# A change to a kernel

A Trainium2 kernel in Tile. Each change is traced through the code before it is run; then its result is given, and at the end why.

## The inputs

From the reference program:

~~~python
D_MODEL = 1024
BATCH = 1
SEQ = 512
DEPTH = 1
D_RNN = D_MODEL // 2
N_RNN_BLOCKS = 8
RNN_BLOCK = D_RNN // N_RNN_BLOCKS
CONV_WIDTH = 4
CONV_LEFT = 2
LRU_C = 8.0
N_ATTN_HEADS = 8
HEAD_DIM = 64
D_ATTN = N_ATTN_HEADS * HEAD_DIM
DILATED_PATTERNS = ((128, 1), (512, 4), (2048, 16))
Q_BLOCK = 128
N_BUCKETS = 32
MAX_DISTANCE = 1024
D_MIX = D_RNN + D_ATTN
D_IN = 2 * D_RNN + 3 * D_ATTN
D_FF = 4 * D_MODEL
EPS = 1e-6
NEG_INF = -1e30
kernel_name = "hybrid_rglru_dilated_attn_block"
_drawn_inputs = setup_inputs
def setup_inputs(seed: int = 0) -> dict:
    key = jax.random.key(seed)
    ks = jax.random.split(key, 24)
    f32 = jnp.float32
    def nrm(k, shape, s):
        return jax.random.normal(k, shape, f32) * s
    def gain(k, shape):
        return 1.0 + 0.02 * jax.random.normal(k, shape, f32)
    def lam(k):
        u = jax.random.uniform(k, (DEPTH, D_RNN), f32, minval=0.9, maxval=0.999)
        s = u ** (1.0 / LRU_C)
        return jnp.log(s) - jnp.log1p(-s)
    return {
        "x": jax.random.normal(ks[0], (BATCH, SEQ, D_MODEL), f32),
        "attn_norm_g": gain(ks[1], (DEPTH, D_MODEL)),
        "w_in": nrm(ks[2], (DEPTH, D_MODEL, D_IN), D_MODEL ** -0.5),
        "conv_w": nrm(ks[3], (DEPTH, CONV_WIDTH, D_RNN), CONV_WIDTH ** -0.5),
        "conv_b": nrm(ks[4], (DEPTH, D_RNN), 0.01),
        "lru_wa_fwd": nrm(ks[5], (DEPTH, N_RNN_BLOCKS, RNN_BLOCK, RNN_BLOCK), RNN_BLOCK ** -0.5),
        "lru_ba_fwd": nrm(ks[6], (DEPTH, D_RNN), 0.01),
        "lru_wx_fwd": nrm(ks[7], (DEPTH, N_RNN_BLOCKS, RNN_BLOCK, RNN_BLOCK), RNN_BLOCK ** -0.5),
        "lru_bx_fwd": nrm(ks[8], (DEPTH, D_RNN), 0.01),
        "lru_lam_fwd": lam(ks[9]),
        "lru_wa_bwd": nrm(ks[10], (DEPTH, N_RNN_BLOCKS, RNN_BLOCK, RNN_BLOCK), RNN_BLOCK ** -0.5),
        "lru_ba_bwd": nrm(ks[11], (DEPTH, D_RNN), 0.01),
        "lru_wx_bwd": nrm(ks[12], (DEPTH, N_RNN_BLOCKS, RNN_BLOCK, RNN_BLOCK), RNN_BLOCK ** -0.5),
        "lru_bx_bwd": nrm(ks[13], (DEPTH, D_RNN), 0.01),
        "lru_lam_bwd": lam(ks[14]),
        "rel_bias": nrm(ks[15], (N_BUCKETS, N_ATTN_HEADS), 0.5),
        "norm_rnn_g": gain(ks[16], (DEPTH, D_RNN)),
        "norm_attn_g": gain(ks[17], (DEPTH, D_ATTN)),
        "w_out": nrm(ks[18], (DEPTH, D_MIX, D_MODEL), D_MIX ** -0.5),
        "mlp_norm_g": gain(ks[19], (DEPTH, D_MODEL)),
        "w_up": nrm(ks[20], (DEPTH, D_MODEL, D_FF), D_MODEL ** -0.5),
        "w_down": nrm(ks[21], (DEPTH, D_FF, D_MODEL), D_FF ** -0.5),
        "final_norm_g": gain(ks[22], (D_MODEL,)),
    }
def setup_inputs(seed=0):
    import zlib
    import numpy as np
    out = dict(_drawn_inputs(seed))
    spreads = {}
    factors = {'lru_ba_fwd': 41.056,
     'lru_bx_fwd': 31.713,
     'lru_ba_bwd': 41.651,
     'lru_bx_bwd': 30.773,
     'norm_rnn_g': 74.933,
     'norm_attn_g': 79.315,
     'mlp_norm_g': 14.172,
     'final_norm_g': 22.615}
    for name, (base, spread) in spreads.items():
        noise = np.random.default_rng([zlib.crc32(name.encode()), seed]).standard_normal(out[name].shape)
        drawn = base * np.exp(spread * noise) if base else spread * noise
        out[name] = __import__('jax').numpy.asarray(drawn.astype(out[name].dtype))
    for name, factor in factors.items():
        out[name] = (out[name] * factor).astype(out[name].dtype)
    return out
~~~

## The kernel

This version passes the check below. Parts that the changes do not touch are left out, as marked.

~~~python
import math
from collections import deque
from contextlib import ExitStack
import numpy as np
import concourse.bass as bass
import concourse.tile as tile
from concourse import mybir
from concourse._compat import with_exitstack
from concourse.masks import make_identity
FT = mybir.dt.float32
FR = mybir.dt.float32r
AF = mybir.ActivationFunctionType
OP = mybir.AluOpType
P = 128
S = 512
D = 1024
KD = D // P
NH = 8
DH = 64
NBUCK = 32
MAXD = 1024
PATTERNS = ((128, 1), (512, 4), (2048, 16))
EPS = 1e-6
LRU_C = 8.0
NEG = -1e30
DFF = 4096
NF = DFF // P
HF = NF // 2
VEC = {}
_o = 0
for _n, _w in (("ag", 8), ("w0", 4), ("w1", 4), ("w2", 4), ("w3", 4), ("cb", 4),
               ("ba0", 4), ("bx0", 4), ("ba1", 4), ("bx1", 4), ("lam", 8),
               ("yg", 8), ("mg", 8)):
    VEC[_n] = _o
    _o += _w
NVEC = _o
def bias_onehot():
    rel = np.arange(-(S - 1), S)
    m = np.zeros(rel.shape, np.int64)
    for window, dil in PATTERNS:
        half = window // (2 * dil)
        m += (rel % dil == 0) & (np.abs(rel) <= half * dil)
    nb = NBUCK // 2
    me = nb // 2
    n = np.abs(rel)
    nf = np.maximum(n, 1).astype(np.float32)
    large = me + (np.log(nf / np.float32(me)) / np.float32(math.log(MAXD / me))
                  * np.float32(nb - me)).astype(np.int32)
    large = np.minimum(large, nb - 1)
    bucket = np.where(rel > 0, nb, 0) + np.where(n < me, n, large)
    oh = np.zeros((NBUCK + 1, 2 * S), np.float32)
    oh[NBUCK, :] = NEG
    idx = np.arange(rel.size)
    keep = m > 0
    oh[bucket[keep], idx[keep]] = 1.0
    oh[NBUCK, idx[keep]] = np.log(m[keep].astype(np.float64)).astype(np.float32)
    return oh
@with_exitstack
def hybrid_kernel(ctx: ExitStack, tc, xT, xn, w_in, w_v, w_out, w_up, w_dn, gates, vecs, rel, onehot, fg, out):
    nc = tc.nc
    consts = ctx.enter_context(tc.tile_pool(name="consts", bufs=1))
    big = ctx.enter_context(tc.tile_pool(name="big", bufs=1))
    stream = ctx.enter_context(tc.tile_pool(name="stream", bufs=3))
# ... lines 64 to 69 stand in the diff
    lastact = {}
    def queue_after(ins, key):
        for prev in lastact.get(key, []):
            tc.add_manual_dep(ins.ins if hasattr(ins, "ins") else ins, (prev.ins if hasattr(prev, "ins") else prev).name,
                              mybir.DependencyInfo(mybir.DependencyClass.NoSync, mybir.DependencyReason.DATA),
                              reason="one activation table at a time")
    def g_(name, dt=FT, shape=(P, S)):
        return work.tile(list(shape), dt, name=name, tag="g", bufs=NG)
    def small(name, w):
        return work.tile([P, w], FT, name=name, tag="sm%d" % w, bufs=8)
    def ps_(name, tag):
        return psum.tile([P, S], FT, name=name, tag=tag, bufs={"pj": 4, "gs": 2, "et": 2}[tag])
    def f(t):
        return t.bitcast(FT)
    vt = consts.tile([P, NVEC], FT, name="vt")
    nc.scalar.dma_start(vt, vecs)
    def vec(n, i):
        return vt[:, VEC[n] + i:VEC[n] + i + 1]
    ones = consts.tile([P, P], FT, name="ones")
    nc.vector.memset(ones, 1.0)
    epsb = consts.tile([P, 1], FT, name="epsb")
    nc.vector.memset(epsb, EPS)
    ident = consts.tile([P, P], FT, name="ident")
    make_identity(nc, ident)
    mhalf = consts.tile([P, 4], FT, name="mhalf")
    nc.gpsimd.memset(mhalf, -0.5)
    warm = consts.tile([P, 1], FT, name="warm")
    act(warm, epsb, AF.Exp)
    pwarm = ps_("pwarm", "et")
    for _ in range(6):
        nc.tensor.matmul(pwarm[:, :P], lhsT=ones, rhs=ones, start=True, stop=True)
    def softplus_consts():
        lam = vt[:, VEC["lam"]:VEC["lam"] + 8]
        e8 = small("e8", 8)
        stt(e8, lam, -1.0, lam, op0=OP.mult, op1=OP.max)
        act(e8, e8, AF.Exp, scale=-1.0)
        z = small("z8", 8)
        nc.vector.tensor_scalar(z, e8, 2.0, None, op0=OP.add)
        nc.vector.reciprocal(z, z)
        nc.vector.tensor_tensor(z, z, e8, op=OP.mult)
        z2 = small("z28", 8)
        nc.vector.tensor_tensor(z2, z, z, op=OP.mult)
        pl = small("pl8", 8)
        nc.vector.tensor_scalar(pl, z2, 1.0 / 19, None, op0=OP.mult)
        for c in (17, 15, 13, 11, 9, 7, 5, 3):
            stt(pl, pl, 1.0 / c, z2, op0=OP.add, op1=OP.mult)
        stt(pl, pl, 1.0, z, op0=OP.add, op1=OP.mult)
        sp = small("sp8", 8)
        nc.vector.tensor_scalar(sp, lam, -1.0, 0.0, op0=OP.mult, op1=OP.max)
        stt(sp, pl, 2.0, sp, op0=OP.mult, op1=OP.add)
        cneg = consts.tile([P, 8], FT, name="cneg")
        nc.vector.tensor_scalar(cneg, sp, -LRU_C, None, op0=OP.mult)
        chalf = consts.tile([P, 8], FT, name="chalf")
        nc.vector.tensor_scalar(chalf, sp, 0.5 * LRU_C, None, op0=OP.mult)
        return cneg, chalf
    cneg, chalf = softplus_consts()
    chunks = []
    for ct in range(8):
        chunks.append(w_in[ct])
    for kp in range(4):
        chunks.append(w_v[kp])
    for p in range(4):
        chunks.append(w_in[8 + p])
        chunks.append(w_in[12 + p])
    for h in range(2):
        for c in range(4):
            chunks.append(w_out[h, c])
    for h in range(2):
        for ff in range(HF):
            chunks.append(w_up[h * HF + ff])
        for n in range(2):
            for kk in range(HF // 2):
                chunks.append(w_dn[h, n, kk])
    C_V, C_QK, C_WO, C_UP = 8, 12, 20, 28
    raws, splits = {}, {}
    st = {"dma": 0, "cv": 0, "rc": 0}
    def emit_dma(i):
        r = stream.tile([P, 1024], FT, name="wraw", tag="wraw", bufs=3)
        nc.sync.dma_start(r, chunks[i])
        raws[i] = r
    def emit_conv(i):
        r = raws.pop(i)
# ... lines 152 to 163 stand in the diff
            emit_dma(st["dma"])
            st["dma"] += 1
        while st["cv"] < min(len(chunks), i + 4):
            emit_conv(st["cv"])
            st["cv"] += 1
    def mm3(o, a, b, first, last):
        nc.tensor.matmul(o, lhsT=a[0], rhs=b[0], start=first, stop=False)
        nc.tensor.matmul(o, lhsT=a[0], rhs=b[1], start=False, stop=False)
        nc.tensor.matmul(o, lhsT=a[1], rhs=b[0], start=False, stop=last)
    h_hi = big.tile([P, KD, S], FR, name="h_hi", tag="bigA")
    h_lo = big.tile([P, KD, S], FR, name="h_lo", tag="bigB")
    xs = [g_("xk") for _ in range(KD)]
    r0 = stream.tile([P, 1024], FT, name="wraw", tag="wraw", bufs=3)
    r1 = stream.tile([P, 1024], FT, name="wraw", tag="wraw", bufs=3)
    def ldx(k):
        nc.sync.dma_start(xs[k], xT[k])
    def ldw(r, c, lo, hi):
        nc.sync.dma_start(r[:, lo * P:hi * P], chunks[c][:, lo * P:hi * P])
    w0 = tuple(stream.tile([P, 1024], FR, name="w" + n, tag="w" + n, bufs=4) for n in ("hi", "lo"))
    w1 = tuple(stream.tile([P, 1024], FR, name="w" + n, tag="w" + n, bufs=4) for n in ("hi", "lo"))
    splits[0], splits[1] = w0, w1
    st["dma"] = 2
    st["cv"] = 2
    def cvw(w, r, lo, hi):
        sl = slice(lo * P, hi * P)
        act(w[0][:, sl], r[:, sl], AF.Copy)
        nc.vector.tensor_tensor(w[1][:, sl], r[:, sl], f(w[0])[:, sl], op=OP.subtract)
    def cvx(k):
        act(h_hi[:, k, :], xs[k], AF.Copy, scale=vec("ag", k))
        stt(h_lo[:, k, :], xs[k], vec("ag", k), f(h_hi)[:, k, :], op0=OP.mult, op1=OP.subtract)
    ssn_ = [consts.tile([P, 4], FT, name="ssn_%d" % n) for n in range(2)]
    def sumsq(tt, n):
        t = g_("xnat")
        nc.sync.dma_start(t, xn[tt, n])
        act(t, t, AF.Square, accum_out=ssn_[n][:, tt:tt + 1])
    ldx(0)
    ldw(r0, 0, 0, 2)
    ldw(r1, 1, 0, 2)
    ldx(1)
    ldw(r0, 0, 2, 4)
    ldx(2)
    ldw(r1, 1, 2, 4)
    ldx(3)
    ldw(r0, 0, 4, 8)
    ldx(4)
    ldw(r1, 1, 4, 8)
    ldx(5)
    ldx(6)
    ldx(7)
    cvx(0)
    cvw(w0, r0, 0, 2)
    cvw(w1, r1, 0, 2)
    cvx(1)
    cvw(w0, r0, 2, 4)
    cvx(2)
    cvw(w1, r1, 2, 4)
    cvx(3)
    cvw(w0, r0, 4, 8)
    cvx(4)
    cvw(w1, r1, 4, 8)
    cvx(5)
    cvx(6)
    cvx(7)
    for tt in range(4):
        for n in range(2):
            sumsq(tt, n)
    def hk(k):
        return (h_hi[:, k, :], h_lo[:, k, :])
    def wk(c, k):
        hi, lo = splits[c]
        return (hi[:, k * P:(k + 1) * P], lo[:, k * P:(k + 1) * P])
    pa, pb = ps_("pxr", "pj"), ps_("pxr", "pj")
    for k in range(KD):
        mm3(pa, wk(0, k), hk(k), k == 0, k == KD - 1)
        mm3(pb, wk(1, k), hk(k), k == 0, k == KD - 1)
    def fan(t, c, n, w):
        base = t[:, c:c + 1]
        return bass.AP(tensor=base.tensor, offset=base.offset, ap=[base.ap[0]] + ([[1, n]] if n > 1 else []) + [[0, w]])
    def rows_of(cols, tag):
        pr = ps_("prow", tag)
        for tt in range(4):
            nc.tensor.transpose(pr[:, tt * P:(tt + 1) * P], cols(tt), ident)
        return pr
    def rstd_cols(ssc, n):
        v = small("rv", 4)
        nc.vector.tensor_scalar(v, ssc, 1.0 / n, EPS, op0=OP.mult, op1=OP.add)
        r = consts.tile([P, 4], FT, name="rcol_%d" % st["rc"])
        st["rc"] += 1
        nc.gpsimd.tensor_tensor(r, v, mhalf, op=OP.pow)
        return r
    def row_tile(cols, tag):
        pr = rows_of(lambda tt: fan(cols, tt, 1, P), tag)
        r = g_("rrow")
        act(r, pr, AF.Copy)
        return r
    def col_sums(ss, tag):
        pc = ps_("pcs", tag)
        for tt in range(4):
            nc.tensor.matmul(pc[:, tt:tt + 1], lhsT=ss[:, tt * P:(tt + 1) * P], rhs=ones[:, 0:1], start=True, stop=True)
        return pc[:, 0:4]
    pump(1)
# ... lines 265 to 271 stand in the diff
    for i in range(2):
        nc.scalar.dma_start(oht[i], onehot[:, i * S:(i + 1) * S])
    nbd = dram.tile([NH, 2 * S], FT, name="nbd")
    def bias_prep():
        for i in range(2):
            pbz = ps_("pbias", "et")
            nc.tensor.matmul(pbz[0:NH, :], lhsT=relt, rhs=oht[i], start=True, stop=True)
            nbs = g_("nbs", shape=(NH, S))
            act(nbs, pbz[0:NH, :], AF.Copy, scale=-1.0)
            nc.scalar.dma_start(nbd[:, i * S:(i + 1) * S], nbs)
    tws = {}
    def load_tw(h):
        t = work.tile([P, 896], FT, name="tw", tag="tw", bufs=4)
        ap = bass.AP(tensor=nbd.tensor, offset=nbd.offset + h * 2 * S, ap=[[1, P], [1, 896]])
        nc.sync.dma_start(t, ap)
        tws[h] = t
    xc, xch, xcl, gt = {}, {}, {}, {}
    gwt, gact = {}, {}
    def gate_weights(t):
        raw = g_("gwr")
        nc.sync.dma_start(raw, gates[t])
        hi, lo = g_("gwh", FR), g_("gwl", FR)
        act(hi, raw, AF.Copy)
        nc.gpsimd.tensor_tensor(lo, raw, f(hi), op=OP.subtract)
        gwt[t] = (hi, lo)
    def conv(t, pp):
        xr = g_("xr")
        nc.vector.tensor_tensor(xr, pp, rstd, op=OP.mult)
        c = g_("xc")
        act(c, xr, AF.Identity, scale=vec("w2", t), bias=vec("cb", t))
        stt(c[:, 2:], xr[:, :S - 2], vec("w0", t), c[:, 2:], op0=OP.mult, op1=OP.add)
        stt(c[:, 1:], xr[:, :S - 1], vec("w1", t), c[:, 1:], op0=OP.mult, op1=OP.add)
        stt(c[:, :S - 1], xr[:, 1:], vec("w3", t), c[:, :S - 1], op0=OP.mult, op1=OP.add)
        h, l = g_("xch", FR), g_("xcl", FR)
# ... lines 306 to 322 stand in the diff
            r = gact[t, 2 * d]
            a = g_("la")
            i1 = act(a, r, AF.Exp, scale=cneg[:, d * 4 + t:d * 4 + t + 1])
            queue_after(i1, "sig")
            i2 = act(r, r, AF.Tanh, scale=chalf[:, d * 4 + t:d * 4 + t + 1])
            lastact.setdefault("exp", []).extend([i1, i2])
            lru_a[t, d] = a
    def lru_sqrt(t):
        for d in range(2):
            i1 = act(gact[t, 2 * d], gact[t, 2 * d], AF.Sqrt)
            queue_after(i1, "exp")
            lastact.setdefault("sqrt", []).append(i1)
    def lru_gelu(t):
# ... lines 336 to 357 stand in the diff
        q = g_("ysq")
        act(q, y, AF.Square)
        if half in ssy:
            nc.vector.tensor_tensor(ssy[half], ssy[half], q, op=OP.add)
        else:
            ssy[half] = q
    def y_split(k, y):
        hi, lo = g_("yh", FR), g_("yl", FR)
        act(hi, y, AF.Copy, scale=vec("yg", k))
# ... lines 367 to 468 stand in the diff
            mn = small("mn", 1)
            nc.vector.tensor_tensor_reduce(t, pss[e], tws[h][:, c0:c0 + S], 1.0, 3.0e38, OP.add, OP.min, mn)
            i1 = act(t, t, AF.Exp, scale=-1.0, bias=mn, accum_out=zs[p][:, 2 * qt + e:2 * qt + e + 1])
            queue_after(i1, "gelu")
            lastact.setdefault("att", []).append(i1)
            en[h].append(t)
        if qt == 3:
            del qs[p], ks[p], tws[2 * p], tws[2 * p + 1]
    def att_t(h, jt):
# ... lines 478 to 519 stand in the diff
        def mk(k):
            def run():
                if k == 0:
                    pump(c)
                    o["p"] = ps_("pqk", tag)
                mm3(o["p"], wk(c, k), hk(k), k == 0, k == KD - 1)
                if k == KD - 1:
                    (k_evac if is_k else q_evac)(p, o["p"])
# ... lines 528 to 534 stand in the diff
        return hi[:, sl], lo[:, sl]
    def wo_thunks(half, c2):
        c = C_WO + half * 4 + c2
        o = {}
        def mk(j, k):
            def run():
                if k == 0:
                    if j == 0:
                        pump(c)
                    o["p"] = ps_("pwo", "pj")
                mm3(o["p"], wok(c, j, k), ycat[half * 4 + k], k == 0, k == 3)
                if k == 3:
                    cc = 2 * c2 + j
# ... lines 548 to 579 stand in the diff
                x1[cc] = xt[:, cc, :]
# ... lines 581 to 602 stand in the diff
            pump(c)
            pw[cc] = ps_("pwo", tags[cc])
        mm3(pw[cc], wok(c, cc % 2, k), ycat[4 + k], k == 0, k == 3)
    def wo_evac(cc):
        t = g_("wot")
        nc.vector.tensor_tensor(t, pw[cc], rr[1], op=OP.mult)
# ... lines 609 to 623 stand in the diff
    fgt = [g_("fgt") for _ in range(2)]
    for n in range(2):
        nc.sync.dma_start(fgt[n], bass.AP(tensor=fg.tensor, offset=fg.offset + n * S, ap=[[0, P], [1, S]]))
    x1n, ssn = {}, {}
    for tt in range(4):
        for n in range(2):
            x1n[tt, n] = None
    r2 = {}
    def x1_transpose(tt, n):
        pt = ps_("pxt", "gs")
        for j in range(4):
            nc.tensor.transpose(pt[:, j * P:(j + 1) * P], x1[4 * n + j][:, tt * P:(tt + 1) * P], ident)
        t = g_("x1n")
        act(t, pt, AF.Copy)
        x1n[tt, n] = t
        s = small("ssn", 1)
        scr = g_("scr")
        act(scr, t, AF.Square, accum_out=s)
        ssn[tt, n] = s
        if n == 1:
            r = consts.tile([P, 1], FT, name="r2_%d" % tt)
            nc.vector.tensor_tensor(r, ssn[tt, 0], s, op=OP.add)
            nc.vector.tensor_scalar(r, r, 1.0 / D, EPS, op0=OP.mult, op1=OP.add)
            nc.vector.reciprocal(r, r)
            r2[tt] = r
    amat = {}
    def h2k(k):
        return (h2h[:, k, :], h2l[:, k, :])
    def up_evac(ff, p):
        r = g_("relu")
        act(r, p, AF.Relu)
        nc.vector.tensor_tensor(r, r, r, op=OP.mult)
        hi, lo = g_("ah", FR), g_("al", FR)
        act(hi, r, AF.Copy)
        nc.vector.tensor_tensor(lo, r, f(hi), op=OP.subtract)
        amat[ff] = (hi, lo)
    sso = {}
    def fin_half(tt, n):
        s = small("sso", 1)
        scr = g_("scr")
        act(scr, x1n[tt, n], AF.Square, accum_out=s)
        sso[tt, n] = s
    def fin(tt):
        r = small("rf", 1)
        nc.vector.tensor_tensor(r, sso[tt, 0], sso[tt, 1], op=OP.add)
        act(r, r, AF.Sqrt, scale=1.0 / D, bias=epsb)
        nc.vector.reciprocal(r, r)
        for n in range(2):
            o = g_("ot")
            stt(o, x1n[tt, n], r, fgt[n], op0=OP.mult, op1=OP.mult)
            nc.sync.dma_start(out[tt * P:(tt + 1) * P, n * S:(n + 1) * S], o)
    for half in range(2):
        c0 = C_UP + half * 32
        start = 0
        if half == 0:
            pump(c0)
            pu = [ps_("pu", "pj"), ps_("pu", "pj")]
            for i in range(2):
                pump(c0 + i)
                for k in range(7):
                    mm3(pu[i], wk(c0 + i, k), h2k(k), k == 0, False)
            for i in range(2):
                mm3(pu[i], wk(c0 + i, 7), h2k(7), False, True)
                up_evac(i, pu[i])
            start = 2
        for ff in range(start, HF):
            pump(c0 + ff)
            p = ps_("pu", "pj")
            for k in range(KD):
                mm3(p, wk(c0 + ff, k), h2k(k), k == 0, k == KD - 1)
            up_evac(ff, p)
            if half == 0 and 2 <= ff < 10:
                x1_transpose((ff - 2) // 2, ff % 2)
        for n in range(2):
            dtag = ("gs", "gs", "et", "et") if n == 0 else ("pj",) * 4
            pd = [ps_("pd", dtag[tt]) for tt in range(4)]
            def dmm(kk, tt):
                hi, lo = splits[c0 + HF + n * 8 + kk // 2]
                sl = slice((kk % 2) * S, (kk % 2 + 1) * S)
                ts = slice(tt * P, (tt + 1) * P)
                ah, al = amat[kk]
                mm3(pd[tt], (ah[:, ts], al[:, ts]), (hi[:, sl], lo[:, sl]), kk == 0, kk == HF - 1)
            def devac(tt):
                stt(x1n[tt, n], pd[tt], r2[tt], x1n[tt, n], op0=OP.mult, op1=OP.add)
# ... lines 708 to 712 left out
            for kk in range(HF - ntail):
                if kk % 2 == 0:
                    pump(c0 + HF + n * 8 + kk // 2)
                for tt in range(4):
                    dmm(kk, tt)
            for kk in range(HF - ntail, HF, 2):
                pump(c0 + HF + n * 8 + kk // 2)
# ... lines 720 to 723 left out
def kernel(**inputs):
# ... lines 725 to 732 left out
    arrs["xT"] = cont(a["x"][0].T.reshape(KD, P, S))
    arrs["xn"] = cont(a["x"][0].reshape(4, P, 2, S).transpose(0, 2, 1, 3))
    wi = a["w_in"][0]
    arrs["w_in"] = cont(wi[:, :2048].reshape(KD, P, 16, P).transpose(2, 1, 0, 3).reshape(16, P, 1024))
    arrs["w_v"] = cont(wi[:, 2048:].reshape(4, 2, P, S).transpose(0, 2, 1, 3).reshape(4, P, 1024))
    arrs["w_out"] = cont(a["w_out"][0].reshape(2, 4, P, 4, 2, P).transpose(0, 3, 2, 4, 1, 5).reshape(2, 4, P, 1024))
    arrs["w_up"] = cont(a["w_up"][0].reshape(KD, P, NF, P).transpose(2, 1, 0, 3).reshape(NF, P, 1024))
    arrs["w_dn"] = cont(a["w_down"][0].reshape(2, 8, 2, P, 2, S).transpose(0, 4, 1, 3, 2, 5).reshape(2, 2, 8, P, 1024))
    g = np.zeros((4, P, 4, P), np.float32)
    for m, n in enumerate(("lru_wa_fwd", "lru_wx_fwd", "lru_wa_bwd", "lru_wx_bwd")):
        w = a[n][0].reshape(4, 2, DH, DH)
        for b in range(2):
            g[:, b * DH:(b + 1) * DH, m, b * DH:(b + 1) * DH] = w[:, b]
    arrs["gates"] = g.reshape(4, P, 4 * P)
    v = {"ag": a["attn_norm_g"][0], "cb": a["conv_b"][0],
         "ba0": a["lru_ba_fwd"][0], "bx0": a["lru_bx_fwd"][0],
         "ba1": a["lru_ba_bwd"][0], "bx1": a["lru_bx_bwd"][0],
# ... lines 750 to 755 left out
    arrs["rel"] = cont(np.concatenate([a["rel_bias"], np.ones((1, NH), np.float32)], axis=0))
# ... lines 757 to 760 left out
    for n, arr in arrs.items():
        feed["in_%s_dram" % n] = arr
        args.append(nc.dram_tensor("in_%s_dram" % n, arr.shape, mybir.dt.from_np(arr.dtype),
                                   kind="ExternalInput").ap())
    args.append(nc.dram_tensor("out_0_dram", (S, D), FT, kind="ExternalOutput").ap())
# ... lines 766 to 768 left out
    return r.results[0]["out_0_dram"].reshape(1, S, D)
~~~

## The check

Each version is built for the chip and then run in the instruction-level simulator with its race detector on. The run must end, and the outputs must be finite and agree with the reference within bounds. A version can fail by a data race, a semaphore race, a deadlock, NaN or inf, wrong values, a read of memory that it has not written, or a refusal by the build. The simulator fills memory that was never written with NaN and refuses most reads of bytes that still belong to an earlier tile. Tile gives a tile its slot at its first write; tiles of one tag take their slots in the order in which the code first writes them, while other ready work may be reordered; a deadlock over slots is found when the kernel is built.

## Change 1, to the kernel above

~~~diff
--- before.py
+++ after.py
@@ -64,6 +64,7 @@
     work = ctx.enter_context(tc.tile_pool(name="work", bufs=1))
     dram = ctx.enter_context(tc.tile_pool(name="dram", bufs=1, space=bass.MemoryType.DRAM))
     psum = ctx.enter_context(tc.tile_pool(name="psum", bufs=1, space=bass.MemoryType.PSUM))
+    ctx.enter_context(tc.manual_schedule(engines={nc.tensor.engine}))
     act = nc.scalar.activation
     stt = nc.vector.scalar_tensor_tensor
     NG = 49
@@ -152,12 +153,7 @@
         hi = stream.tile([P, 1024], FR, name="whi", tag="whi", bufs=4)
         lo = stream.tile([P, 1024], FR, name="wlo", tag="wlo", bufs=4)
         act(hi, r, AF.Copy)
-        if i < C_WO + 3:
-            for hf in range(2):
-                sl = slice(hf * S, (hf + 1) * S)
-                nc.gpsimd.tensor_tensor(lo[:, sl], r[:, sl], f(hi)[:, sl], op=OP.subtract)
-        else:
-            nc.vector.tensor_tensor(lo, r, f(hi), op=OP.subtract)
+        nc.vector.tensor_tensor(lo, r, f(hi), op=OP.subtract)
         splits[i] = (hi, lo)
     def pump(i):
         while st["dma"] < min(len(chunks), i + 4):
@@ -265,7 +261,6 @@
     ssx = small("ssx", 4)
     nc.vector.tensor_tensor(ssx, ssn_[0], ssn_[1], op=OP.add)
     rcol = rstd_cols(ssx, D)
-    rstd = row_tile(rcol, "et")
     relt = consts.tile([NBUCK + 1, NH], FT, name="relt")
     nc.scalar.dma_start(relt, rel)
     oht = [work.tile([NBUCK + 1, S], FT, name="oht", tag="g", bufs=NG) for _ in range(2)]
@@ -306,17 +301,18 @@
         act(h, c, AF.Copy)
         nc.vector.tensor_tensor(l, c, f(h), op=OP.subtract)
         xc[t], xch[t], xcl[t] = c, h, l
-    def lru_gates(t):
-        hi, lo = gwt.pop(t)
-        for m, n in enumerate(("ba0", "bx0", "ba1", "bx1")):
-            pg = ps_("pg", "gs")
-            sl = slice(m * P, (m + 1) * P)
-            mm3(pg, (hi[:, sl], lo[:, sl]), (xch[t], xcl[t]), True, True)
-            o = g_("ga")
-            lastact.setdefault("sig", []).append(act(o, pg, AF.Sigmoid, bias=vec(n, t)))
-            gact[t, m] = o
-        for m in (1, 3):
-            nc.vector.tensor_tensor(gact[t, m], gact[t, m], xc[t], op=OP.mult)
+    def lru_gate(t, m):
+        hi, lo = gwt[t]
+        pg = ps_("pg", "pj")
+        sl = slice(m * P, (m + 1) * P)
+        mm3(pg, (hi[:, sl], lo[:, sl]), (xch[t], xcl[t]), True, True)
+        o = g_("ga")
+        lastact.setdefault("sig", []).append(act(o, pg, AF.Sigmoid, bias=vec(("ba0", "bx0", "ba1", "bx1")[m], t)))
+        gact[t, m] = o
+        if m in (1, 3):
+            nc.vector.tensor_tensor(o, o, xc[t], op=OP.mult)
+        if m == 3:
+            del gwt[t], xc[t], xch[t], xcl[t]
     lru_a, lru_t = {}, {}
     def lru_exp(t):
         for d in range(2):
@@ -336,22 +332,36 @@
         i1 = act(gt[t], gt[t], AF.Gelu_apprx_tanh)
         queue_after(i1, "sqrt")
         lastact.setdefault("gelu", []).append(i1)
-    hsum = {}
-    def lru_scan(t):
+    def scan_ops(t):
         hs = []
-        for d in range(2):
-            r = gact.pop((t, 2 * d))
-            ix = gact.pop((t, 2 * d + 1))
-            a = lru_a.pop((t, d))
-            stt(r, a, 1.0, r, op0=OP.add, op1=OP.mult)
-            nc.vector.tensor_tensor(ix, ix, r, op=OP.mult)
-            if d == 0:
-                nc.vector.tensor_tensor_scan(r, a, ix, 0.0, op0=OP.mult, op1=OP.add)
-            else:
-                nc.vector.tensor_tensor_scan(r[:, ::-1], a[:, ::-1], ix[:, ::-1], 0.0, op0=OP.mult, op1=OP.add)
-            hs.append(r)
-        nc.vector.tensor_tensor(hs[0], hs[0], hs[1], op=OP.add)
-        hsum[t] = hs[0]
+        def one(d):
+            def pre():
+                r, ix, a = gact[t, 2 * d], gact.pop((t, 2 * d + 1)), lru_a[t, d]
+                stt(r, a, 1.0, r, op0=OP.add, op1=OP.mult)
+                nc.vector.tensor_tensor(ix, ix, r, op=OP.mult)
+                hs.append(ix)
+            def run():
+                r, ix, a = gact.pop((t, 2 * d)), hs.pop(), lru_a.pop((t, d))
+                if d == 0:
+                    nc.vector.tensor_tensor_scan(r, a, ix, 0.0, op0=OP.mult, op1=OP.add)
+                else:
+                    nc.vector.tensor_tensor_scan(r[:, ::-1], a[:, ::-1], ix[:, ::-1], 0.0, op0=OP.mult, op1=OP.add)
+                hs.append(r)
+            return [pre, run]
+        def both():
+            g = gt.pop(t)
+            nc.vector.tensor_tensor(hs[0], hs[0], hs[1], op=OP.add)
+            nc.vector.tensor_tensor(g, g, hs[0], op=OP.mult)
+            y_sq(t, g, 0)
+            yrnn[t] = g
+        ops = one(0)
+        p1, r1 = one(1)
+        def pre1():
+            keep = hs.pop()
+            p1()
+            hs.append(keep)
+            hs[0], hs[1] = hs[1], hs[0]
+        return ops + [pre1, r1, both]
     ycat = {}
     ssy = {}
     def y_sq(k, y, half):
@@ -367,102 +377,99 @@
         stt(lo, y, vec("yg", k), f(hi), op0=OP.mult, op1=OP.subtract)
         ycat[k] = (hi, lo)
     yrnn = {}
-    def lru_out(t):
-        lru_scan(t)
-        g = gt.pop(t)
-        nc.vector.tensor_tensor(g, g, hsum.pop(t), op=OP.mult)
-        y_sq(t, g, 0)
-        yrnn[t] = g
-    def rnn_scaled():
-        r = row_tile(rstd_cols(col_sums(ssy[0], "gs"), S), "gs")
-        for t in range(4):
-            y = yrnn.pop(t)
-            nc.vector.tensor_tensor(y, y, r, op=OP.mult)
-            y_split(t, y)
-    def proj(c, tag):
-        pump(c)
-        p = ps_("pp", tag)
-        for k in range(KD):
-            mm3(p, wk(c, k), hk(k), k == 0, k == KD - 1)
-        return p
+    rr = {}
+    def rnn_rows():
+        rr[0] = row_tile(rstd_cols(col_sums(ssy[0], "et"), S), "et")
+    def rnn_scaled(t):
+        y = yrnn.pop(t)
+        nc.vector.tensor_tensor(y, y, rr[0], op=OP.mult)
+        y_split(t, y)
+    def proj_thunks(c, tag, done):
+        o = {}
+        def mk(k):
+            def run():
+                if k == 0:
+                    pump(c)
+                    o["p"] = ps_("pp", tag)
+                mm3(o["p"], wk(c, k), hk(k), k == 0, k == KD - 1)
+                if k == KD - 1:
+                    done(o["p"])
+            return run
+        return [mk(k) for k in range(KD)]
     def gate_evac(t, p):
         g = g_("gt")
         nc.vector.tensor_tensor(g, p, rstd, op=OP.mult)
         gt[t] = g
-    p2 = proj(2, "pj")
-    conv(0, pa)
-    gate_weights(0)
-    p3 = proj(3, "pj")
-    conv(1, pb)
-    conv(2, p2)
-    gate_weights(1)
-    p4 = proj(4, "pj")
-    conv(3, p3)
-    lru_gates(0)
-    gate_evac(0, p4)
-    gate_weights(2)
-    p5 = proj(5, "pj")
-    lru_gates(1)
-    gate_evac(1, p5)
-    gate_weights(3)
-    p6 = proj(6, "pj")
-    lru_gates(2)
-    gate_evac(2, p6)
-    p7 = proj(7, "pj")
-    lru_gates(3)
-    gate_evac(3, p7)
-    bias_prep()
-    pv = [ps_("pv", t) for t in ("pj", "pj", "et", "et")]
-    for kp in range(4):
-        pump(C_V + kp)
-        hi, lo = splits[C_V + kp]
-        for k2 in range(2):
-            k = 2 * kp + k2
-            sl = slice(k2 * S, (k2 + 1) * S)
-            for tt in range(4):
-                tsl = slice(tt * P, (tt + 1) * P)
-                mm3(pv[tt], (h_hi[:, k, tsl], h_lo[:, k, tsl]), (hi[:, sl], lo[:, sl]), k == 0, k == KD - 1)
-        if kp == 0:
+    def weave(main, sub, first, step):
+        for n, th in enumerate(main):
+            th()
+            if sub and n >= first and (n - first) % step == 0:
+                sub.popleft()()
+    pxr = {0: pa, 1: pb}
+    for t in (2, 3):
+        for th in proj_thunks(t, "pj", lambda p, t=t: pxr.__setitem__(t, p)):
+            th()
+    rstd = row_tile(rcol, "et")
+    for t in range(4):
+        gate_weights(t)
+    for t in range(4):
+        conv(t, pxr.pop(t))
+    subs = deque((lambda t=t, m=m: lru_gate(t, m)) for t in range(4) for m in range(4))
+    pv = {}
+    vtag = {0: "et", 2: "gs", 3: "gs", 1: "et"}
+    def v_thunk(k, tt):
+        def run():
+            c = C_V + k // 2
+            if tt == 0 and k % 2 == 0:
+                pump(c)
+            if k == 0:
+                pv[tt] = ps_("pv", vtag[tt])
+            hi, lo = splits[c]
+            sl = slice((k % 2) * S, (k % 2 + 1) * S)
+            tsl = slice(tt * P, (tt + 1) * P)
+            mm3(pv[tt], (h_hi[:, k, tsl], h_lo[:, k, tsl]), (hi[:, sl], lo[:, sl]), k == 0, k == KD - 1)
+        return run
+    weave([v_thunk(k, tt) for k in range(KD) for tt in (0, 2, 3, 1)], subs, 10, 2)
+    vs = big.tile([P, 4, S], FT, name="vs", tag="bigC")
+    for tt in range(4):
+        act(vs[:, tt, :], pv[tt], AF.Copy, scale=rcol[:, tt:tt + 1])
+    def exps(t):
+        def run():
+            lru_exp(t)
+        return run
+    for t in range(4):
+        weave(proj_thunks(4 + t, "pj", lambda p, t=t: gate_evac(t, p)), subs, 1, 2)
+        if t == 0:
+            while subs:
+                subs.popleft()()
+            bias_prep()
+            load_tw(0)
+            load_tw(1)
+        if t == 1:
             lru_exp(0)
             lru_exp(1)
-        elif kp == 1:
+        if t == 2:
             lru_exp(2)
             lru_exp(3)
-    vs = big.tile([P, 4, NH // 2, 4, DH], FR, name="vs", tag="bigC")
-    for tt in range(4):
-        sc = rcol[:, tt:tt + 1]
-        pvr = pv[tt].rearrange("p (h e d) -> p h e d", h=NH // 2, e=2)
-        for e in range(2):
-            hs = 3 * e
-            ls = 1 + e
-            act(vs[:, tt, :, hs, :], pvr[:, :, e, :], AF.Copy, scale=sc)
-            stt(vs[:, tt, :, ls, :], pvr[:, :, e, :], sc, f(vs)[:, tt, :, hs, :], op0=OP.mult, op1=OP.subtract)
     qs, ks = {}, {}
-    def split(t, name):
-        hi, lo = g_(name + "h", FR), g_(name + "l", FR)
-        act(hi, t, AF.Copy)
-        nc.vector.tensor_tensor(lo, t, f(hi), op=OP.subtract)
-        return hi, lo
     def q_evac(p, pp):
         t = g_("qraw")
         stt(t[:, ::-1], pp, -(DH ** -0.5), rstd, op0=OP.mult, op1=OP.mult)
-        qs[p] = split(t, "q")
+        qs[p] = t
     def k_evac(p, pp):
         t = g_("kraw")
         nc.vector.tensor_tensor(t, pp, rstd, op=OP.mult)
-        ks[p] = split(t, "k")
+        ks[p] = t
     et, en, zs = {}, {}, {}
     def att_s(p, qt):
         if qt == 0:
             en[2 * p], en[2 * p + 1] = [], []
             zs[p] = small("zz", 8)
         pss = [ps_("ps", "gs") for _ in range(2)]
-        (qh, ql), (kh, kl) = qs[p], ks[p]
         c0 = P * qt
-        for n, (a, b) in enumerate(((qh, kh), (qh, kl), (ql, kh))):
-            for e in range(2):
-                r = slice(64 * e, 64 * e + 64)
-                nc.tensor.matmul(pss[e], lhsT=a[r, c0:c0 + P], rhs=b[r, :], start=n == 0, stop=n == 2)
+        for e in range(2):
+            r = slice(64 * e, 64 * e + 64)
+            nc.tensor.matmul(pss[e], lhsT=qs[p][r, c0:c0 + P], rhs=ks[p][r, :], start=True, stop=True)
         for e in range(2):
             h = 2 * p + e
             t = g_("e")
@@ -478,42 +485,37 @@
         pt = ps_("pt", "et")
         for qt in range(4):
             nc.tensor.transpose(pt[:, qt * P:(qt + 1) * P], en[h][qt][:, jt * P:(jt + 1) * P], ident)
-        hi, lo = g_("eth", FR), g_("etl", FR)
-        act(hi, pt, AF.Copy)
-        nc.vector.tensor_tensor(lo, pt, f(hi), op=OP.subtract)
-        et[h, jt] = (hi, lo)
+        t = g_("ett")
+        act(t, pt, AF.Copy)
+        et[h, jt] = t
         if jt == 3:
             del en[h]
-    pav, ypair = {}, {}
-    def att_av(h, jt):
-        e, p = h % 2, h // 2
-        if jt == 0:
-            pav[h] = ps_("pav", "pj")
-        stn = vs[:, jt, p, 2 * e:2 * e + 2, :].rearrange("p s d -> p (s d)")
-        hi, lo = et.pop((h, jt))
-        nc.tensor.matmul(pav[h], lhsT=stn, rhs=hi, start=jt == 0, stop=False)
-        nc.tensor.matmul(pav[h], lhsT=stn, rhs=lo, start=False, stop=jt == 3)
-        if jt == 3:
-            pp = pav.pop(h)
-            if e == 0:
-                ypair[p] = g_("yu")
-            y = ypair[p]
-            a = slice(64 * e, 64 * e + 64)
-            b = slice(64 - 64 * e, 128 - 64 * e)
-            tmp = g_("avt")
-            act(tmp[a, :], pp[b, :], AF.Copy)
-            nc.vector.tensor_tensor(y[a, :], pp[a, :], tmp[a, :], op=OP.add)
-            if e == 1:
-                rz = small("rz", 8)
-                nc.vector.reciprocal(rz, zs.pop(p))
-                rzb = g_("rzb")
-                nc.vector.tensor_copy(rzb, fan(rz, 0, 8, DH))
-                pr = rows_of(lambda tt: rzb[:, tt * P:(tt + 1) * P], "et")
-                yu = ypair.pop(p)
-                y = g_("yp")
-                nc.vector.tensor_tensor(y[:, ::-1], pr, yu, op=OP.mult)
-                y_sq(4 + p, y, 1)
-                y_split(4 + p, y)
+    pav, zrow, rzbs = {}, {}, {}
+    def att_z(p):
+        rz = small("rz", 8)
+        nc.vector.reciprocal(rz, zs.pop(p))
+        rzb = g_("rzb")
+        nc.vector.tensor_copy(rzb, fan(rz, 0, 8, DH))
+        rzbs[p] = rzb
+    def att_r(p):
+        rzb = rzbs.pop(p)
+        pr = rows_of(lambda tt: rzb[:, tt * P:(tt + 1) * P], "et")
+        zrow[p] = g_("zrow")
+        act(zrow[p], pr, AF.Copy)
+    def att_av(p, jts):
+        if 0 in jts:
+            pav[p] = ps_("pav", "pj")
+        for jt in jts:
+            for e in range(2):
+                a = slice(64 * e, 64 * e + 64)
+                h = 2 * p + e
+                nc.tensor.matmul(pav[p][a, :], lhsT=vs[:, jt, h * DH:(h + 1) * DH], rhs=et.pop((h, jt)),
+                                 start=jt == 0, stop=jt == 3)
+        if 3 in jts:
+            y = g_("yp")
+            nc.vector.tensor_tensor(y[:, ::-1], pav.pop(p), zrow.pop(p), op=OP.mult)
+            y_split(4 + p, y)
+            y_sq(4 + p, y, 1)
     def q_thunks(p, is_k, tag="pj"):
         c = C_QK + 2 * p + is_k
         o = {}
@@ -528,7 +530,6 @@
             return run
         return [mk(k) for k in range(KD)]
     x1 = {}
-    rr = {}
     def wok(c, j, k):
         hi, lo = splits[c]
         sl = slice((j * 4 + k) * P, (j * 4 + k + 1) * P)
@@ -548,32 +549,34 @@
                     nc.vector.tensor_tensor(x1[cc], x1[cc], o["p"], op=OP.add)
             return run
         return [mk(j, k) for j in range(2) for k in range(4)]
+    side = deque()
+    def aside(n):
+        for _ in range(n):
+            if side:
+                side.popleft()()
+    for t in range(4):
+        lru_sqrt(t)
     for th in q_thunks(0, 0):
         th()
     for t in range(4):
-        lru_sqrt(t)
-    for th in q_thunks(0, 1):
+        lru_gelu(t)
+        side.extend(scan_ops(t))
+    for n, th in enumerate(q_thunks(0, 1)):
         th()
-    for t in range(4):
-        lru_gelu(t)
-    load_tw(0)
-    load_tw(1)
-    for th in q_thunks(1, 0):
-        th()
+        if n in (2, 5):
+            aside(1)
     fillers = deque()
     def fill(n):
         for _ in range(n):
             if fillers:
                 fillers.popleft()()
-    fill_plan = {0: [q_thunks(1, 1)], 1: [q_thunks(2, 0), q_thunks(2, 1)], 2: [q_thunks(3, 0), q_thunks(3, 1)],
+    fill_plan = {0: [q_thunks(1, 0), q_thunks(1, 1)], 1: [q_thunks(2, 0), q_thunks(2, 1)],
+                 2: [q_thunks(3, 0), q_thunks(3, 1)],
                  3: [wo_thunks(0, 0), wo_thunks(0, 1)], 4: [wo_thunks(0, 2), wo_thunks(0, 3)]}
     for i in range(5):
         for l in fill_plan[i]:
             fillers.extend(l)
-        if i < 4:
-            lru_out(i)
         if i == 3:
-            rnn_scaled()
             xt = big.tile([P, KD, S], FT, name="xt", tag="bigA")
             nc.sync.dma_start(xt, xT.rearrange("k p s -> p k s"))
             for cc in range(KD):
@@ -581,22 +584,38 @@
         for u in range(4):
             if i < 4:
                 att_s(i, u)
-                if u == 1 and i < 3:
+                if u == 0 and i < 3:
                     load_tw(2 * i + 2)
-                if u == 3 and i < 3:
+                if u == 2 and i < 3:
                     load_tw(2 * i + 3)
-            fill(2)
+                if i < 2 or (i == 2 and u < 2):
+                    aside(2)
+            if u == 2 and i >= 1:
+                att_av(i - 1, (0, 1))
+            if u == 0 and i >= 2:
+                att_av(i - 2, (2, 3))
+            if i == 2 and u == 3:
+                rnn_rows()
+                for t in range(4):
+                    rnn_scaled(t)
+            fill(1 if i else 2)
             if i >= 1:
-                for e in range(2):
-                    att_t(2 * i - 2 + e, u)
-                    fill(1)
-                for e in range(2):
-                    att_av(2 * i - 2 + e, u)
+                att_t(2 * i - 2, u)
+                fill(2)
+                att_t(2 * i - 1, u)
+                if u == 0:
+                    att_z(i - 1)
+                if u == 1:
+                    att_r(i - 1)
+                fill(1)
+            else:
+                fill(2)
         fill(16)
+    assert not side and not fillers
     h2h = big.tile([P, KD, S], FR, name="h2h", tag="bigB")
     h2l = big.tile([P, KD, S], FR, name="h2l", tag="bigC")
     pw = {}
-    tags = ["pj", "pj", "pj", "pj", "gs", "gs", "et", "et"]
+    tags = ["gs", "gs", "pj", "pj", "pj", "pj", "et", "et"]
     def wo_b(cc, k):
         c = C_WO + 4 + cc // 2
         if k == 0:
@@ -609,15 +628,24 @@
         nc.vector.tensor_tensor(x1[cc], x1[cc], t, op=OP.add)
         act(h2h[:, cc, :], x1[cc], AF.Copy, scale=vec("mg", cc))
         stt(h2l[:, cc, :], x1[cc], vec("mg", cc), f(h2h)[:, cc, :], op0=OP.mult, op1=OP.subtract)
-    for cc in range(3):
+    wo_b(0, 0)
+    wo_b(0, 1)
+    att_av(3, (2, 3))
+    wo_b(0, 2)
+    for cc in (1, 2):
         for k in range(3):
             wo_b(cc, k)
+    cs = col_sums(ssy[1], "et")
+    rc1 = rstd_cols(cs, S)
+    for k in range(3):
+        wo_b(3, k)
     for cc in range(3):
         wo_b(cc, 3)
-    rr[1] = row_tile(rstd_cols(col_sums(ssy[1], "et"), S), "et")
-    for cc in range(3):
+    rr[1] = row_tile(rc1, "et")
+    wo_b(3, 3)
+    for cc in range(4):
         wo_evac(cc)
-    for cc in range(3, 8):
+    for cc in range(4, 8):
         for k in range(4):
             wo_b(cc, k)
         wo_evac(cc)
~~~

### Trace

1. The diff, hunk by hunk.
- `tc.manual_schedule(engines={nc.tensor.engine})` is added for TensorE.
- `emit_conv`: every `wlo` subtract is now on VectorE.
- `rstd = row_tile(rcol, "et")` moves after projections 2 and 3.
- `lru_gate(t, m)`: one gate per call, PSUM tag "pj" instead of "gs".
- `scan_ops` replaces `lru_scan` and `lru_out` with five thunks per t.
- Projections are woven; `pv` uses tags et, gs, gs, et; `vs` becomes FT `[P, 4, S]`; q and k stay FT; scores are one matmul per head.
- `att_t` makes one FT copy; `att_z`, `att_r` are new; `att_av` writes both heads into one "pj" tile.
- The `side` queue, the main loop and the tail are reordered; `tags` is permuted.

2. Manual schedule. Its definition is not printed and the Trainium skill does not say what it does. The steps below assume the strict case, TensorE in written order, and look for a matmul that needs a slot freed only by later TensorE work.

3. Start, "pj" with 4 slots. `pa`, `pb` and projections 2, 3 fill all four. They are freed by `conv`, whose first line reads `rstd`. `row_tile(rcol, "et")` is written after projection 3 and takes an "et" slot beside `pwarm`, so it needs no "pj" slot. Weight slots: `pump(1)` converts chunks 2 to 4; chunk 4 is the fifth "whi" tile and waits for the readers of `w0`, the `pa` matmuls, already written. `pump(2)` and `pump(3)` wait on chunks 1 and 2 likewise. No cycle.

4. Chunks consumed out of order? The V weave uses chunks 8 to 11 before projections 4 to 7. At this point `st["cv"]` is 7 (`pump(3)` converts up to i+4 = 7, exclusive), so chunks 3, 4, 5, 6 hold the four "whi"/"wlo" slots of `bufs=4`. Chunk 3 is read by projection 3 and then freed; 4, 5, 6 are unread.

5. The first `v_thunk(0, 0)` has `tt == 0 and k % 2 == 0`, so it calls `pump(8)`. The loop `while st["cv"] < min(len(chunks), i + 4)` converts chunks 7, 8, 9, 10, 11, in that order:
- chunk 7: `act(hi, r, AF.Copy)` takes the slot freed by chunk 3. Live: 4, 5, 6, 7.
- chunk 8: a fifth "whi" tile, which needs one of 4, 5, 6, 7 released.
Those are read only by `proj_thunks(4 + t, "pj", ...)`, written after the whole V weave. The V matmul `mm3(pv[tt], ..., (hi[:, sl], lo[:, sl]), ...)` reads `splits[8]`. In written order TensorE stands at the V matmul, which waits for chunk 8's slot, which waits for projection 4, behind it on TensorE. The `chunks` list (`w_in[0..7]`, then `w_v`) and `C_V = 8` are unchanged. That is a cycle.

6. Does it hold if TensorE may be reordered? Then projection 4 would have to run ahead of V. Its output is a "pj" tile, and tiles of one tag are first written in code order. Before it in "pj" come the gate tiles drawn in `weave(..., subs, 10, 2)`: n = 10, 12, ..., 30 gives 11 `pg` tiles. Those read `gwt`, `xch`, `xcl`, none of which depends on V. Their slots are freed by the sigmoid `act(o, pg, AF.Sigmoid, ...)`, on ScalarE. With free reordering, the 11 gates and then projection 4 could run first and release chunk 4. So the cycle of step 5 depends on TensorE keeping written order, which the added line asks for by name; the weave, fill and thunk placement is written for that order.

7. The "g" tag under that escape. Before projection 4: `oht` 2, `rstd` 1, gate weights 8 live plus raws, conv 12 live plus `xr`, 11 gate outputs: about 35, under `NG = 49`. It does not block the escape, so the added line decides.

8. A second obstacle on ScalarE. `emit_conv(8)` writes `act(hi, r, AF.Copy)` before the sigmoids in code order, but ScalarE is outside the manual set, so a blocked copy need not hold the sigmoids. This adds nothing to step 5.

9. Remaining places, briefly. V weave: `pv` takes both "et" and both "gs" slots; `rstd`'s `prow` is freed by its copy. `vs` evacuation is written right after, before `bias_prep` asks for "et". Gates: 11 in the weave, 4 in projection 4 (n = 1, 3, 5, 7), 1 drained; all 16 precede `lru_exp(0)`. `del gwt[t], xc[t]...` at m == 3 follows the last use.

10. `scan_ops`. `pre` appends ix0; `run` pops it and appends r0. `pre1`: keep = r0, `p1` appends ix1, append gives [ix1, r0], the swap gives [r0, ix1]; `r1` pops ix1 and appends r1; `both` adds them. Count: 20 thunks; `aside(1)` twice, then 8 + 8 + 4 possible, so the queue is empty before `rnn_rows` at i = 2, u = 3. The values match the old scan.

11. `att_av`. e = 0 writes partitions 0-63, e = 1 partitions 64-127 of one bank, each with `start=jt == 0`. The Trainium skill, "PSUM — Partial Sum Buffer", states that a first matmul clears bits only on the quadrants it writes, so the two groups are independent; both have K = 128 from partition 0, so they are column tiles of one row group. `et[h, 0]`, `et[h, 1]` exist at u = 2; `et[h, 3]` and `zrow` exist by the next u = 0. `zs[p]` is complete at i = p, u = 3, before `att_z(p)` at i = p + 1. In `att_s` the two row tiles write separate `pss[e]` tiles.

12. bigA: `xt` at i = 3 needs the readers of `h_hi` done; `q_thunks(3, 1)` finish in `fill(16)` of i = 2. bigC: `h2l` is first written in `wo_evac`, after `att_av(3, (2, 3))`, the last reader of `vs`. Tail: `pav[3]` holds one "pj" slot until that call; `pw[0]`, `pw[1]` take "gs", `pw[2]`, `pw[3]` "pj", and `pcs`, `prow` "et". These fit.

13. Weighing. The attention, scan and tail changes close on their own lines. The one fault is steps 4-5: `pump(C_V)` needs a fifth live weight tile in a tag of four, while the readers of chunks 4 to 7 stand behind the V matmuls on TensorE. With TensorE held to written order the cycle exists on every schedule and is met at build time, before any value is produced. Step 6 leaves an escape only if the added line does not fix the order. The forecast is a deadlock over the "whi"/"wlo" slots.

Verdict before the run: it deadlocks (chance of passing: 7 in 100).

### Result

The version deadlocked.

~~~text
DeadlockException: Deadlock detected!
Tile xt_1498 (needed by I-1499, InstDMACopy from kernel.py::581) is waiting for a slot of tag 'bigA' of pool 'big' (bufs=1); all of that tag's slots are held by h_hi_123.
Tile whi_439 (needed by I-441, InstActivation from kernel.py::155) is waiting for a slot of tag 'whi' (without tag= or offset=, a tile's tag is its name) of pool 'stream' (bufs=4); all of that tag's slots are held by whi_271, whi_290, whi_321, whi_435.
Tile wraw_433 (needed by I-434, InstDMACopy from kernel.py::149) is waiting for a slot of tag 'wraw' (without tag= or offset=, a tile's tag is its name) of pool 'stream' (bufs=3); all of that tag's slots are held by wraw_427, wraw_429, wraw_431.
If the tiles on a line above must be live at the same time, raise bufs= for their tag or give some of them another tag.
  line 794, in kernel: with _tile.TileContext(nc) as tc:
~~~

## Trying a fix

Step 5 found it: `whi_439` at line 155 is likely chunk 8, held out by chunks 4 to 7 in the four `whi` slots (`bufs=4`). `wraw_433` and `xt_1498` wait behind it. Chunk order must follow the new reading order: V before projections 4 to 7.

~~~diff
--- before.py
+++ after.py
@@ -126,8 +126,10 @@
     cneg, chalf = softplus_consts()
     chunks = []
-    for ct in range(8):
+    for ct in range(4):
         chunks.append(w_in[ct])
     for kp in range(4):
         chunks.append(w_v[kp])
+    for ct in range(4, 8):
+        chunks.append(w_in[ct])
     for p in range(4):
         chunks.append(w_in[8 + p])
@@ -142,5 +144,5 @@
             for kk in range(HF // 2):
                 chunks.append(w_dn[h, n, kk])
-    C_V, C_QK, C_WO, C_UP = 8, 12, 20, 28
+    C_V, C_QK, C_WO, C_UP = 4, 12, 20, 28
     raws, splits = {}, {}
     st = {"dma": 0, "cv": 0, "rc": 0}
@@ -439,5 +441,5 @@
         return run
     for t in range(4):
-        weave(proj_thunks(4 + t, "pj", lambda p, t=t: gate_evac(t, p)), subs, 1, 2)
+        weave(proj_thunks(8 + t, "pj", lambda p, t=t: gate_evac(t, p)), subs, 1, 2)
         if t == 0:
             while subs:
~~~

V reads chunks 4 to 7 and the gate projections 8 to 11, so each `pump(i)` adds only chunk i + 3, whose slot chunk i - 1 leaves after matmuls already written. The total stays 12 before `C_QK`, so later indices hold. The risk is a second fault that the deadlock hid, in the "g" tag, the PSUM tags or the reordered tail; counts there come out under their limits, but several lines are left out. Chance of passing: 85 in 100.

The patched version passed the check.

The run confirms that the deadlock is gone and no second fault shows in the simulator; the patched version was not run on a chip. The patch cures the fault and leaves the change's order of the matmuls as it was. The forecast's "each `pump(i)` adds only chunk i + 3" is false: `pump(1)` adds chunks 2 to 4. Nor are the freeing matmuls always "already written": `pump(c0 + 1)` adds chunk 32 before `wk(c0, 7)`, chunk 28's last reader. Nothing TensorE meets before that reader needs chunk 32.

## Why change 1 failed

A weight slot returns only after its tile's readers, and `pump` converts in the order of `chunks`, so TensorE must not wait for a chunk whose slot is held by chunks that it reads only later. Here V waited for chunk 8 while chunks 4 to 7 held all four slots. A small departure from list order is harmless where no such wait arises. The rule comes from the code and the message; that `tc.manual_schedule` holds TensorE in written order is inferred from the deadlock. The kernel before the change began reading its chunks in list order, which protected the same `pump`.

On a chip. The build stops while the instructions are being ordered, so no program exists and nothing reaches a chip.

The trace in hindsight. The forecast of a deadlock was right, and step 5 decided it. One detail of step 12 is false. At i = 2 the queue holds 16 thunks and each u runs `fill(1)`, `fill(2)` and `fill(1)`, so `q_thunks(3, 1)` finish in the last `fill(1)` of u = 3 and `fill(16)` finds the queue empty. The readers of `h_hi` still precede `xt`, so the step's conclusion stands. Steps 2 and 6 rested on a guess about `tc.manual_schedule`, whose definition is not printed. The deadlock settles that the escape of step 6 was not taken; a version without that line was not run. The patched version leaves the scan, attention and tail code unchanged and passes the simulator check, which agrees with steps 9 to 11 and with the conclusion of step 12.

To carry over. When a change reorders the matmul phases that read weights streamed through a tag with few slots, compare the order of the chunk list with the new order of the readers. At each prefetch call, count the converted tiles whose readers are still to come against `bufs`, and ask whether a matmul ahead of those readers needs the tile that would not fit.
